# A change to a kernel

A Trainium2 kernel in Tile. Each change is traced through the code before it is run; then its result is given, and at the end why.

## The inputs

From the reference program:

~~~python
D_MODEL = 1024
BATCH = 1
SEQ = 512
DEPTH = 1
POOL_WINDOWS = (2, 4, 8, 16)
POOL_GROUPS = 4
POOL_W = D_MODEL // 2
POOL_GC = POOL_W // POOL_GROUPS
HEAD_DIM = 64
B_HEADS = 8
B_W = B_HEADS * HEAD_DIM
IDX_HEADS = 8
IDX_DIM = 32
DSA_TOPK = 256
C_HEADS = 8
C_KV_GROUPS = 2
C_W = C_HEADS * HEAD_DIM
KVW = C_KV_GROUPS * HEAD_DIM
CMP_LEN = 32
CMP_STRIDE = 16
SLC_LEN = 64
SLC_N = 16
WIN = 512
FORCE_BONUS = 1e4
N_BRANCH = 3
QBLK = 128
LN_EPS = 1e-5
NEG = -1e30
ALPHA = (2 * DEPTH) ** 0.25
BETA = (8 * DEPTH) ** -0.25
IN_WIDTHS = (POOL_W, POOL_W,
             B_W, HEAD_DIM, HEAD_DIM, B_W,
             IDX_HEADS * IDX_DIM, IDX_DIM, IDX_HEADS,
             C_W, KVW, KVW, KVW, KVW, KVW, KVW,
             C_HEADS * 3, C_W,
             N_BRANCH * D_MODEL)
N_IN = sum(IN_WIDTHS)
kernel_name = "hybrid_pool_dsa_nsa_deepnorm"
_drawn_inputs = setup_inputs
def setup_inputs(seed: int = 0) -> dict:
    key = jax.random.key(seed)
    ks = jax.random.split(key, 19)
    nrm = lambda k, shape, s: jax.random.normal(k, shape, jnp.float32) * s
    L, D = DEPTH, D_MODEL
    return {
        "x": nrm(ks[0], (BATCH, SEQ, D), 1.0),
        "w_in": nrm(ks[1], (L, D, N_IN), D ** -0.5),
        "b_in": nrm(ks[2], (L, N_IN), 0.02),
        "pool_w": nrm(ks[3], (L, POOL_GROUPS, POOL_GC, POOL_GC), POOL_GC ** -0.5),
        "pool_b": nrm(ks[4], (L, POOL_GROUPS, POOL_GC), 0.02),
        "pool_scale": 1.0 + nrm(ks[5], (L, POOL_W), 0.02),
        "cmp_pos_k": nrm(ks[6], (L, CMP_LEN, HEAD_DIM), 0.1),
        "cmp_pos_v": nrm(ks[7], (L, CMP_LEN, HEAD_DIM), 0.1),
        "cmp_w1_k": nrm(ks[8], (L, CMP_LEN * HEAD_DIM, HEAD_DIM), (CMP_LEN * HEAD_DIM) ** -0.5),
        "cmp_w2_k": nrm(ks[9], (L, HEAD_DIM, HEAD_DIM), HEAD_DIM ** -0.5),
        "cmp_w1_v": nrm(ks[10], (L, CMP_LEN * HEAD_DIM, HEAD_DIM), (CMP_LEN * HEAD_DIM) ** -0.5),
        "cmp_w2_v": nrm(ks[11], (L, HEAD_DIM, HEAD_DIM), HEAD_DIM ** -0.5),
        "w_proj_a": nrm(ks[12], (L, POOL_W, D), POOL_W ** -0.5 * BETA),
        "w_proj_b": nrm(ks[13], (L, B_W, D), B_W ** -0.5 * BETA),
        "w_proj_c": nrm(ks[14], (L, C_W, D), C_W ** -0.5 * BETA),
        "w_o": nrm(ks[15], (L, D, D), D ** -0.5 * BETA),
        "ln_g": 1.0 + nrm(ks[16], (L, D), 0.02),
        "ln_b": nrm(ks[17], (L, D), 0.02),
    }
def setup_inputs(seed=0):
    import zlib
    import numpy as np
    out = dict(_drawn_inputs(seed))
    spreads = {}
    factors = {'b_in': 8.0,
     'pool_b': 8.0,
     'pool_scale': 8.0,
     'cmp_pos_k': 8.0,
     'cmp_pos_v': 8.0,
     'cmp_w1_k': 8.0,
     'cmp_w2_k': 8.0,
     'cmp_w1_v': 4.354,
     'cmp_w2_v': 4.023,
     'w_proj_b': 3.043,
     'w_proj_c': 2.923,
     'ln_g': 2.86,
     'ln_b': 2.874}
    for name, (base, spread) in spreads.items():
        noise = np.random.default_rng([zlib.crc32(name.encode()), seed]).standard_normal(out[name].shape)
        drawn = base * np.exp(spread * noise) if base else spread * noise
        out[name] = __import__('jax').numpy.asarray(drawn.astype(out[name].dtype))
    for name, factor in factors.items():
        out[name] = (out[name] * factor).astype(out[name].dtype)
    return out
~~~

## The kernel

This version passes the check below. Parts that the changes do not touch are left out, as marked.

~~~python
from contextlib import ExitStack
import concourse.bass as bass
import concourse.tile as tile
from concourse import mybir
from concourse._compat import with_exitstack
F32 = mybir.dt.float32
F32R = mybir.dt.float32r
BF = mybir.dt.bfloat16
F16 = mybir.dt.float16
AF = mybir.ActivationFunctionType
OP = mybir.AluOpType
AX = mybir.AxisListType
PSUM = bass.MemoryType.PSUM
S = 512
D = 1024
NT = S // 128
KT = D // 128
NEG = -1e30
MARK = -3e38
PSC = 2.0 ** 14
ALPHA = 2.0 ** 0.25
NV = 352
I_IQ, I_KK, I_CQ, I_KC, I_VC, I_CZ, I_BQ, I_BZ, I_AX, I_AZ, I_G = (
    1, 3, 5, 9, 10, 11, 15, 19, 23, 27, 31)
NTILES = I_G + 24
EARLY = (0, I_KK)
@with_exitstack
def trunk(ctx, tc, a, out, dbg=None):
    nc = tc.nc
    dbg = dbg or (lambda *_: None)
    cp = ctx.enter_context(tc.tile_pool(name="cp", bufs=1))
    bp = ctx.enter_context(tc.tile_pool(name="bp", bufs=1))
    sp = ctx.enter_context(tc.tile_pool(name="sp", bufs=2))
    pd = ctx.enter_context(tc.tile_pool(name="pd", bufs=2, space=PSUM))
    pm = ctx.enter_context(tc.tile_pool(name="pm", bufs=1, space=PSUM))
    pq = ctx.enter_context(tc.tile_pool(name="pq", bufs=3, space=PSUM))
    pv = ctx.enter_context(tc.tile_pool(name="pv", bufs=2, space=PSUM))
    BUFS = {"x": 8, "wst": 2, "wh": 2, "wl": 2, "s": 3, "p": 2, "pt": 2, "t": 19, "b": 6}
    def big(tag, name, dt=F32, shape=(128, 2, 512)):
        return bp.tile(list(shape), dt, tag=tag, name=name, bufs=BUFS[tag])
    def sm(name, n=8, bufs=4):
        return sp.tile([128, n], F32, tag=name, name=name, bufs=bufs)
    def dps(name):
        return pd.tile([128, 512], F32, tag="pd", name=name)
    def qps(name):
        return pq.tile([128, 512], F32, tag="pq", name=name)
    def mps(name):
        return pm.tile([128, 512], F32, tag="pm", name=name)
    def f(ap):
        return ap.bitcast(F32)
    def split(h, l, src):
        nc.scalar.activation(h, src, AF.Copy)
        nc.vector.tensor_sub(l, src, f(h))
    def mm3(ps, wh, wl, rh, rl, start, stop):
        nc.tensor.matmul(ps, wh, rh, start=start, stop=False)
        nc.tensor.matmul(ps, wh, rl, start=False, stop=False)
        nc.tensor.matmul(ps, wl, rh, start=False, stop=stop)
    def const(name):
        t = cp.tile(list(a[name].shape), F32, name=name)
        nc.sync.dma_start(t, a[name])
        return t
    POOL = [False]
    def load_w(src, n, tag="w"):
        st = big("wst", f"{tag}_st", F32, (128, 1024))
        h = big("wh", f"{tag}_h", F32R, (128, 1024))
        l = big("wl", f"{tag}_l", F32R, (128, 1024))
        with tc.high_priority():
            nc.sync.dma_start(st[:, :n], src)
            nc.scalar.activation(h[:, :n], st[:, :n], AF.Copy)
            eng = nc.gpsimd if POOL[0] else nc.vector
            eng.tensor_sub(l[:, :n], st[:, :n], f(h[:, :n]))
        return h, l
# ... lines 73 to 76 left out
    def load_x(k):
        st = xst[k // 4][:, k % 4]
        dma = nc.sync.dma_start(st, a["xT"][:, k, :])
        split(xh[k // 2][:, k % 2, :], xl[k // 2][:, k % 2, :], st)
        return dma
    def load_early(i, c, n):
        if i not in early:
            early[i] = [big(t, f"w{i}{c}", d, (128, 1024)) for t, c, d in (
                ("s", "s", F32), ("t", "h", F32R), ("t", "l", F32R))]
        s = slice(c * 1024 // n, (c + 1) * 1024 // n)
        st, h, l = early[i]
        nc.sync.dma_start(st[:, s], a["wt"][i][:, s])
        split(h[:, s], l[:, s], st[:, s])
# ... lines 90 to 97 left out
    def X(part, k, s0=0, s1=S):
        return (xh, xl)[part][k // 2][:, k % 2, s0:s1]
    bhalf = cp.tile([128, NTILES], F32, name="bhalf")
    nc.vector.tensor_scalar(bhalf, bias, 0.5, None, op0=OP.mult)
    def dense(i, m=128, s0=0, ps=None):
        wh, wl = early[i][1:] if i in early else load_w(a["wt"][i], 1024, f"w{i}")
        ps = (ps or dps)(f"d{i}")
        n = S - s0
        for k in range(KT):
            w = slice(k * 128, k * 128 + m)
            mm3(ps[:m, :n], wh[:, w], wl[:, w], X(0, k, s0), X(1, k, s0), k == 0, k == KT - 1)
            yield
        return ps[:, :n], bias[:, i:i + 1]
    def hi(dst, src, b):
        nc.scalar.activation(dst, src, AF.Identity, bias=b)
    def lo(dst, src, b, h):
        nc.vector.scalar_tensor_tensor(dst, src, b, f(h), op0=OP.add, op1=OP.subtract)
    LOW, UPP = slice(0, 64), slice(64, 128)
    def keystack(name, ps, b, r):
        o = LOW if r == UPP else UPP
        kk = big("t", name, F32R)
        with tc.high_priority():
            hi(kk[r, 0], ps[r], b[r])
            lo(kk[r, 1], ps[r], b[r], kk[r, 0])
        nc.gpsimd.tensor_copy(kk[o], f(kk[r]))
        return kk
    def keypair(g):
        ps, b = yield from dense(I_KK + g, ps=dps if g else qps)
        return [keystack(f"kk{g}{i}", ps, b, (LOW, UPP)[i]) for i in range(2)]
    def queries(i, name):
        ps, b = yield from dense(i)
        q = big("t", name, F32R)
        with tc.high_priority():
            for hh, r, o in ((0, LOW, UPP), (1, UPP, LOW)):
                hi(q[r, hh], ps[r], b[r])
                lo(q[o, hh], ps[r], b[r], q[r, hh])
        return q
    VH = cp.tile([128, NT, 320], F16, name="vh")
    VL = cp.tile([128, NT, 320], F16, name="vl")
    IW = cp.tile([128, NT, 8], F32, name="iw")
    GS = cp.tile([128, NT, 24], F32, name="gs")
    vscale = cp.tile([128, 1], F32, name="vscale")
    yscale = cp.tile([128, 1], F32, name="yscale")
    ident = cp.tile([128, 128], F32, name="ident")
    WV = []
    def values_load():
        for c in range(4):
            st = big("ppss"[c], f"wvst{c}", F32, (128, 2, NV))
            h = big("t", f"wvh{c}", F32R, (128, 2, NV))
            l = big("t", f"wvl{c}", F32R, (128, 2, NV))
            with tc.high_priority():
                nc.sync.dma_start(st, a["wve"][:, 2 * c:2 * c + 2, :])
                split(h, l, st)
            WV.append((h, l))
# ... lines 152 to 156 left out
        mx = sm("vmx", NT, 1)
# ... lines 158 to 174 left out
    VS = []
    def vscales():
        vv, mx = VS
        nc.vector.tensor_reduce(mx[:, :1], mx, AX.X, OP.max)
        vm = qps("vmt")[:, :128]
        nc.tensor.transpose(vm, mx[:, :1].to_broadcast([128, 128]), ident)
        e2 = sm("ve2", 1, 1)
        nc.vector.tensor_reduce(e2, vm, AX.X, OP.max)
        nc.vector.tensor_scalar(e2, e2, 2.0 ** -100, None, op0=OP.max)
        eb = sp.tile([128, 1], mybir.dt.uint32, name="eb", bufs=1)
        nc.vector.tensor_scalar(eb, e2.bitcast(mybir.dt.uint32), 0x7F800000, None, op0=OP.bitwise_and)
        nc.vector.reciprocal(vscale, eb.bitcast(F32))
        nc.vector.tensor_scalar(vscale, vscale, 2.0 ** 13, None, op0=OP.mult)
        nc.vector.tensor_scalar(yscale, eb.bitcast(F32), 2.0 ** -14 / PSC, None, op0=OP.mult)
        for i in range(2):
            t, v = slice(2 * i, 2 * i + 2), vv[i]
            nc.scalar.activation(VH[:, t], v[:, :, :320], AF.Copy, scale=vscale)
            nc.vector.scalar_tensor_tensor(VL[:, t], v[:, :, :320], vscale, VH[:, t], op0=OP.mult, op1=OP.subtract)
        yield
    KI = cp.tile([128, 512], F32R, name="ki")
    QI, KB, negm = [], [], {}
    def dsa_keys():
        ps, b = yield from dense(0, m=96, ps=qps)
        hi(KI[64:96], ps[64:96], b[64:96])
        lo(KI[96:128], ps[64:96], b[64:96], KI[64:96])
        nc.gpsimd.tensor_copy(KI[0:64], f(KI[64:128]))
        KB.append(keystack("kb", ps, b, LOW))
    def index_queries(i):
        ps, b = yield from dense(I_IQ + i, s0=128, ps=dps if i else qps)
        for hh in range(4):
            if hh % 2 == 0:
                q2 = big("t", f"qi{i}{hh}", F32R)
            q = q2[:, hh % 2, :384]
            r = [slice(32 * (hh ^ z), 32 * (hh ^ z) + 32) for z in range(4)]
            l, o = (r[2], r[3]) if hh % 2 == 0 else (r[3], r[2])
            nc.gpsimd.memset(f(q[o]), 0.0)
            hi(q[r[0]], ps[r[0]], b[r[0]])
            lo(q[l], ps[r[0]], b[r[0]], q[r[0]])
            hi(q[r[1]], ps[r[0]], b[r[0]])
            QI.append(q)
    def index_scores(j):
        n = (j + 1) * 128
        acc = cp.tile([128, n], F32, name=f"acc{j}")
        for h in range(8):
            ps = qps(f"is{j}{h}")[:, :n]
            nc.tensor.matmul(ps, QI[h][:, (j - 1) * 128:j * 128], KI[:, :n], start=True, stop=True)
            rel = big("b", "rel", F32, (128, 512))[:, :n]
            nc.scalar.activation(rel, ps, AF.Relu)
            if h == 0:
                nc.vector.tensor_scalar(acc, rel, IW[:, j, 0:1], None, op0=OP.mult)
            else:
                nc.vector.scalar_tensor_tensor(acc, rel, IW[:, j, h:h + 1], acc, op0=OP.mult, op1=OP.add)
            yield
        dg = acc[:, j * 128:n]
        nc.vector.tensor_add(dg, dg, cmask[:, 384:512])
        dbg(f"score{j}", acc)
        negm[j] = acc
    def topk_round(j):
        m8 = sm("m8", 8, 6)
        nc.vector.max(m8, negm[j])
        nc.vector.match_replace(negm[j], m8, negm[j], MARK)
    def topk_end(j):
        nc.vector.tensor_scalar(negm[j], negm[j], MARK, NEG, op0=OP.not_equal, op1=OP.mult)
        dbg(f"negm{j}", negm[j])
    KCH = cp.tile([128, 2, 32], F32R, name="kch")
    KCL = cp.tile([128, 2, 32], F32R, name="kcl")
    VC = [cp.tile([128, 2, 4, 64], BF, name=f"vc{p}") for p in range(3)]
    CP = {}
    def compress_in(i, nm):
        pos = const("pos" + nm)
        w1s = big("s", "w1s", F32, (128, 16, 64))
        w1h = big("t", "w1h", F32R, (128, 16, 64))
        w1l = big("t", "w1l", F32R, (128, 16, 64))
        nc.sync.dma_start(w1s, a["w1" + nm])
        split(w1h, w1l, w1s)
        ps, b = yield from dense(i)
        bk = big("s", "bk", F32, (128, 2, 31, 16))
        for g in range(2):
            r = (LOW, UPP)[g]
            for hf in range(2):
                nc.vector.scalar_tensor_tensor(
                    bk[64 * hf:64 * hf + 64, g],
                    ps[r, 16 * hf:16 * hf + 496].rearrange("p (n l) -> p n l", l=16), b[r],
                    pos[r, None, 16 * hf:16 * hf + 16].to_broadcast([64, 31, 16]),
                    op0=OP.add, op1=OP.add)
        bh = big("t", "bkh", F32R, (128, 62, 16))
        bl = big("t", "bkl", F32R, (128, 62, 16))
        split(bh, bl, bk.rearrange("p g n l -> p (g n) l"))
        CP[nm] = w1h, w1l, bh, bl
    def compress_w2(nm, m):
        w2s = big("b", "w2s", F32, (64, m))
        w2h, w2l = (cp.tile([64, m], F32R, name=n + nm) for n in ("w2h", "w2l"))
        nc.sync.dma_start(w2s, a["w2" + nm])
        split(w2h, w2l, w2s)
        return w2h, w2l
    def compress_mid(nm):
        w1h, w1l, bh, bl = CP[nm]
        ps = mps("cp" + nm)[:64, :62]
# ... lines 273 to 276 left out
        th = sp.tile([64, 62], F32, name="th", bufs=1)
        nc.scalar.activation(th, ps, AF.Tanh, scale=0.5)
        z = big("b", "hz", F32, (64, 2, 4, 32))
        nc.vector.memset(z, 0.0)
        for g in range(2):
            c = slice(31 * g, 31 * g + 31)
            nc.vector.scalar_tensor_tensor(z[:, g, :, :31], th[:, None, c].to_broadcast([64, 4, 31]), 1.0,
                                           ps[:, None, c].to_broadcast([64, 4, 31]), op0=OP.add, op1=OP.mult)
        zh = big("b", "hth", F32R, (64, 2, 4, 32))
        zl = big("b", "htl", F32R, (64, 2, 4, 32))
        split(zh, zl, z)
        CP[nm] = zh, zl
    def compress_k():
        HH, HL, w2h, w2l = CP["k"] + W2[0]
        ps = qps("kc")[:, :64].rearrange("p (g n) -> p g n", g=2)
        mm3(ps, w2h, w2l, HH[:, :, 0, :], HL[:, :, 0, :], True, True)
        nc.scalar.activation(KCH, ps, AF.Copy, scale=0.5)
        nc.vector.scalar_tensor_tensor(KCL, ps, 0.5, f(KCH), op0=OP.mult, op1=OP.subtract)
        yield
    def compress_v():
        HH, HL, w2h, w2l = CP["v"] + W2[1]
        bmask = const("bmask")
        v32 = sp.tile([128, 2, 64], F32, name="vc32", bufs=1)
        ps = qps("vc")[:, :128].rearrange("p (g d) -> p g d", g=2)
        for g in range(2):
            mm3(ps[:, g], HH[:, g].rearrange("p r n -> p (r n)"), HL[:, g].rearrange("p r n -> p (r n)"),
                w2h, w2l, True, True)
        nc.vector.tensor_scalar(v32, ps, vscale, 0.5, op0=OP.mult, op1=OP.mult)
        for p in range(3):
            v1 = sp.tile([128, 2, 64], BF, name="vc1", bufs=2)
            nc.vector.tensor_copy(v1, v32)
            if p < 2:
                nc.vector.tensor_sub(v32, v32, v1)
            for g in range(2):
                nc.vector.tensor_mul(VC[p][:, g], v1[:, g, None, :].to_broadcast([128, 4, 64]),
                                     bmask[:, :, None].to_broadcast([128, 4, 64]))
        yield
    def silu2(i, dst):
        ps, b = yield from dense(i)
        z = big("b", "z", F32, (128, 512))
        with tc.high_priority():
            nc.scalar.activation(dst, ps, AF.Tanh, scale=0.5, bias=bhalf[:, i:i + 1])
            hi(z, ps, b)
        nc.vector.scalar_tensor_tensor(dst, dst, 1.0, z, op0=OP.add, op1=OP.mult)
    class Unit:
        def __init__(self, nm, acc, j, Q, K, mask, vcol, gate, start):
            self.nm, self.acc, self.j, self.Q, self.K = nm, acc, j, Q, K
            self.mask, self.vcol, self.gate, self.start = mask, vcol, gate, start
            self.nsub = 1 if j < 2 else 2
            self.pt = None
        def front(self, u):
            nm, j, Q, K, gate = self.nm, self.j, self.Q, self.K, self.gate
            n, nk = (j + 1) * 128, j + 1
            nsub = self.nsub
            nh = 4 // nsub
            s = big("s", "s" + nm, F32, (128, nh, n))
            mx, den = sm("mx", 4), sm("den", 4)
            for i in range(nh):
                h = u * nh + i
                ps = qps("qk" + nm)[:, :n]
                q = Q[h // 2][:, h % 2, j * 128:(j + 1) * 128]
                nc.tensor.matmul(ps, q, K[:, 0, :n], start=True, stop=False)
                nc.tensor.matmul(ps, q, K[:, 1, :n], start=False, stop=True)
                nc.vector.tensor_tensor_reduce(s[:, i], ps, self.mask, 1.0, -3e38, OP.add, OP.max, mx[:, i:i + 1])
                yield
            nb = sm("nb", 4)
            nc.vector.tensor_scalar(nb[:, :nh], mx[:, :nh], -0.125, None, op0=OP.mult)
            for i in range(nh):
                nc.scalar.activation(s[:, i], s[:, i], AF.Exp, scale=0.125, bias=nb[:, i:i + 1],
                                     accum_out=den[:, i:i + 1])
            r = sm("r", 4)
            nc.vector.reciprocal(r[:, :nh], den[:, :nh])
            if gate is None:
                nc.vector.tensor_scalar(r[:, :nh], r[:, :nh], PSC, None, op0=OP.mult)
            else:
                nc.vector.tensor_mul(r[:, :nh], r[:, :nh], gate[:, u * nh:(u + 1) * nh])
            p = big("p", "p" + nm, F16, (128, 2, nh, n))
            for i in range(nh):
                nc.scalar.activation(p[:, 0, i], s[:, i], AF.Copy, scale=r[:, i:i + 1])
                self.last = nc.vector.scalar_tensor_tensor(p[:, 1, i], s[:, i], r[:, i:i + 1], p[:, 0, i],
                                                           op0=OP.mult, op1=OP.subtract)
            m = 2 * nh * nk
            if u == 0:
                self.pt = big("pt", "pt" + nm, F16, (128, nsub * m, 128))
            nc.sync.dma_start_transpose(self.pt[:, u * m:(u + 1) * m, :], p.rearrange("p z i n -> p (z i n)"))
        def back(self):
            if self.nsub == 1:
                pw = self.pt.rearrange("p (z s i k) t -> p z i k s t", z=2, s=2, i=2)
            else:
                pw = self.pt.rearrange("p (s z i k) t -> p z i k s t", s=2, z=2, i=2)
            start = self.start
            for k in range(self.j + 1):
                for z, v in ((0, VH), (0, VL), (1, VH)):
                    for hf in range(2):
                        nc.tensor.matmul(self.acc[64 * hf:64 * hf + 64], v[:, k, self.vcol:self.vcol + 64],
                                         pw[:, z, hf, k], start=start, stop=False, skip_group_check=True)
                    start = False
                yield
    def cmp_probs(g, Q):
        ps = mps("sc").rearrange("p (j h n) -> p j h n", j=4, h=4)
        for j in range(NT):
            yield
            for h in range(4):
                q = Q[h // 2][:, h % 2, j * 128:(j + 1) * 128]
                nc.tensor.matmul(ps[:, j, h, :], q, KCH[:, g, :], start=True, stop=False)
                nc.tensor.matmul(ps[:, j, h, :], q, KCL[:, g, :], start=False, stop=True)
        s = big("b", "cs", F32, (128, 4, 4, 32))
        for j in range(NT):
            nc.vector.tensor_add(s[:, j], ps[:, j], mcmp[:, j, None, :].to_broadcast([128, 4, 32]))
        sv = s.rearrange("p j h n -> p (j h) n")
        mx, den, r = sm("cmx", 16, 1), sm("cden", 16, 1), sm("cr", 16, 1)
        nc.vector.tensor_reduce(mx, sv, AX.X, OP.max)
        nc.vector.tensor_sub(sv, sv, mx[:, :, None].to_broadcast([128, 16, 32]))
        nc.scalar.activation(sv, sv, AF.Exp, scale=0.125)
        nc.vector.tensor_reduce(den, sv, AX.X, OP.add)
        nc.vector.reciprocal(r, den)
        rv = r.rearrange("p (j h) -> p j h", h=4)
        nc.vector.tensor_mul(rv, rv, GS[:, :, 12 * g:12 * g + 12:3])
        nc.vector.tensor_scalar(rv[:, 0], rv[:, 0], rowv, None, op0=OP.mult)
        nc.vector.tensor_mul(sv, sv, r[:, :, None].to_broadcast([128, 16, 32]))
        p = big("b", "cpp", F16, (128, 2, 512))
        s2 = s.rearrange("p j h n -> p (j h n)")
        nc.scalar.activation(p[:, 0], s2, AF.Copy)
        nc.vector.tensor_sub(p[:, 1], s2, p[:, 0])
        pt = sp.tile([128, 8, 128], F16, name="cpt", bufs=1)
        nc.sync.dma_start_transpose(pt, p.rearrange("p z n -> p (z n)"))
        return pt
    def cmp_av(acc, j, g, pt):
        for e in range(2):
            for z, vp in ((0, 0), (0, 1), (0, 2), (1, 0), (1, 1)):
                nc.tensor.matmul(acc[:, e, :], VC[vp][:, g, 2 * e:2 * e + 2, :].rearrange("p a d -> p (a d)"),
                                 pt[:, 4 * z + j, :], start=False, stop=False, skip_group_check=True)
    def finish(acc, j, Z, y):
        c = slice(j * 128, j * 128 + 128)
        nc.vector.scalar_tensor_tensor(y[:, :, c], acc, yscale, Z[:, :, c], op0=OP.mult, op1=OP.mult)
    def psum_acc(name):
        return pv.tile([128, 2, 128], F32, tag="pv", name=name)
    YA = []
    PL = {}
    def pool_setup():
        plw = big("b", "plw", F32, (128, 4, 128))
        nc.sync.dma_start(plw, a["pool_w"])
        pl = big("t", "plhl", F32R, (128, 2, 4, 128))
        split(pl[:, 0], pl[:, 1], plw)
        PL["w"] = pl
        for n in ("pool_b", "pool_scale", "rcnt"):
            PL[n] = const(n)
    def pool_x(g):
        w = 2 << g
        ps, b = yield from dense(I_AX + g)
# ... lines 427 to 442 left out
        split(ph[:, 0], ph[:, 1], x0)
    def pool_z(g):
        z = PL["z", g] = big("b", "za", F32, (128, 512))
        yield from silu2(I_AZ + g, z)
        nc.gpsimd.tensor_scalar(z, z, PL["pool_scale"][:, g:g + 1], 0.5, op0=OP.mult, op1=OP.mult)
    def pool_y(g):
        z = PL["z", g]
        ph = PL["x", g]
        ps = mps("pool")
        mm3(ps, PL["w"][:, 0, g], PL["w"][:, 1, g], ph[:, 0], ph[:, 1], True, True)
        yield
        nc.vector.scalar_tensor_tensor(z, ps, PL["pool_b"][:, g:g + 1], z, op0=OP.add, op1=OP.mult)
        if g % 2 == 0:
            YA.append((big("t", f"yah{g}", F32R), big("t", f"yal{g}", F32R)))
        split(YA[g // 2][0][:, g % 2], YA[g // 2][1][:, g % 2], z)
        dbg(f"ya{g}", z)
    M32 = []
    def gate_d(d, br):
        i = I_G + 3 * d + br
        ps, b = yield from dense(i)
        t = big("b", "tg", F32, (128, 512))
        with tc.high_priority():
            nc.scalar.activation(t, ps, AF.Tanh, scale=0.5, bias=bhalf[:, i:i + 1])
        return t
    def branch_d(d, br, Y, t, dst):
        wh, wl = load_w(a["wp"][br, d], 512, f"wp{br}")
        ps = dps("pp")
        for e in range(4):
            w = slice(e * 128, e * 128 + 128)
            yh, yl = Y[e // 2]
            mm3(ps, wh[:, w], wl[:, w], yh[:, e % 2], yl[:, e % 2], e == 0, e == 3)
            yield
        with tc.high_priority():
            nc.vector.scalar_tensor_tensor(dst, t, 1.0, ps, op0=OP.add, op1=OP.mult)
    tg, YS, MH, ML = {}, {}, [], []
    def merge_g(br, d):
        tg[br, d] = yield from gate_d(d, br)
    def merge(br, d):
        if d + 1 < KT:
            yield from merge_g(br, d + 1)
# ... lines 483 to 487 left out
        else:
# ... lines 489 to 491 left out
            if br == 1:
# ... lines 493 to 496 left out
                dbg(f"m{d}", m)
    def split_y(br, src):
        YS[br] = []
        for g in range(2):
            h, l = big("t", f"yh{br}{g}", F32R), big("t", f"yl{br}{g}", F32R)
            split(h, l, src[g])
            YS[br].append((h, l))
    kk, qc, qb, zc, zb, cpt = {}, {}, {}, {}, {}, {}
    YC, YB = [], []
    def gate(d, g, i, e, name):
        if e == 0:
            d[g] = big("t", name)
        yield from silu2(i, d[g][:, e])
    def f_kk(g):
        kk[g] = yield from keypair(g)
    def f_qc(g, e):
        q = yield from queries(I_CQ + 2 * g + e, f"cq{g}{e}")
        qc.setdefault(g, []).append(q)
    def f_qb(g, e):
        q = yield from queries(I_BQ + 2 * g + e, f"bq{g}{e}")
        qb.setdefault(g, []).append(q)
    def f_zc(g, e):
        yield from gate(zc, g, I_CZ + 2 * g + e, e, f"zc{g}")
    def f_zb(g, e):
        yield from gate(zb, g, I_BZ + 2 * g + e, e, f"zb{g}")
    def f_cp(g):
        cpt[g] = yield from cmp_probs(g, qc[g])
    def f_pool():
        pool_setup()
        return
        yield
    flags = set()
    class Stream:
        def __init__(self, items):
            self.items, self.cur, self.credit, self.done = list(items), None, 0.0, set()
        def step(self, n=1.0):
            self.credit += n
            while self.credit >= 1:
                if self.cur is None:
                    while self.items and isinstance(self.items[0], str) and self.items[0] in flags:
                        self.items.pop(0)
                    if not self.items or isinstance(self.items[0], str):
                        self.credit = 0
                        return False
                    self.key = self.items.pop(0)
                    self.cur = self.key[0](*self.key[1:])
                try:
                    next(self.cur)
                    self.credit -= 1
                except StopIteration:
                    self.cur = None
                    self.done.add((self.key[0].__name__, *(z for z in self.key[1:] if isinstance(z, int))))
            return True
        def until(self, *keys):
            while any(k not in self.done for k in keys):
                assert self.step(1.0), keys
        def rest(self):
            while self.step(1.0):
                pass
# ... lines 556 to 558 left out
    W2 = [compress_w2("k", 128), compress_w2("v", 64)]
    st = Stream([(dsa_keys,)])
    st2 = Stream([(f_kk, 0)])
    for n in (2, 1, 1, 1, 1, 1, 2):
        for _ in range(n):
            st.step()
        for _ in range(n):
            st2.step()
    Stream([(index_queries, 0), (f_qc, 0, 0), (index_queries, 1), (f_qc, 0, 1), (values,)]).rest()
    mcmp, rowv = const("mcmp"), const("rowv")
    POOL[0] = True
    F = Stream([(compress_in, I_KC, "k"), (vscales,), (compress_in, I_VC, "v"), (f_zc, 0, 0), (f_zc, 0, 1),
                (compress_mid, "k"), (f_qc, 1, 0), (compress_mid, "v"), (compress_k,),
                (f_qc, 1, 1), (f_pool,), (compress_v,), (f_cp, 0),
                (pool_x, 0), (pool_x, 1), (pool_z, 0), (pool_z, 1), (f_kk, 1), (pool_y, 0), (pool_y, 1), (f_zc, 1, 0),
                (pool_x, 2), (pool_x, 3), (f_zc, 1, 1), (pool_z, 2), (pool_z, 3), (pool_y, 2), (f_cp, 1),
                (f_qb, 0, 0), (pool_y, 3), (merge_g, 0, 0), "c0"] +
               [(merge, 0, d) for d in range(4)] +
               [(f_qb, 0, 1), (f_zb, 0, 0), (f_zb, 0, 1)] +
               [(merge, 0, d) for d in range(4, KT)] +
               [(merge_g, 2, 0), "c1", (f_qb, 1, 0), (f_qb, 1, 1), (f_zb, 1, 0), (f_zb, 1, 1)] +
               [(merge, 2, d) for d in range(KT)])
    ix = Stream([(index_scores, j) for j in (1, 2, 3)])
    while ix.step():
        F.step(1.5)
    rounds = [(topk_round, j) for _ in range(16) for j in (1, 2, 3)] + [(topk_end, j) for j in (1, 2, 3)]
    tkn = [0.0]
    def tk(n):
        tkn[0] += n
        while rounds and tkn[0] >= 1:
            tkn[0] -= 1
            fn, j = rounds.pop(0)
            fn(j)
    work = []
    for g in range(2):
        for j in (3, 2, 1, 0):
            for br in range(2):
                work.append(("c", g, j, br))
    for g in range(2):
        for j in range(NT):
            work.append(("b", g, j, 0))
    LAG = 2
    backs = []
    accs = {}
    nsub = 0
    def tick(n):
        F.step(n)
    def flush(limit):
        while backs and backs[0][0] <= limit:
            _, un, w = backs.pop(0)
            if limit == 1000:
                tick(8)
            kind, g, j, br = w
            for _ in un.back():
                tick(RATE[kind] * 0.1)
            if kind == "b":
                F.until(("f_zb", g, 0), ("f_zb", g, 1))
                finish(un.acc, j, zb[g], YB[g])
            elif br == 1:
                F.until(("f_cp", g), ("compress_v",), ("f_zc", g, 0), ("f_zc", g, 1))
                cmp_av(un.acc, j, g, cpt[g])
                finish(un.acc, j, zc[g], YC[g])
                if j == 0:
                    flags.add(f"c{g}")
                    if g == 1:
                        split_y(2, YC)
    RATE = {"c": 11.0, "b": 10.0}
    for w in work:
        kind, g, j, br = w
        if kind == "c":
            if br == 0:
                accs[w[:3]] = psum_acc(f"yc{g}{j}")
            F.until(*([("f_kk", g)] if g else []), *([("f_qc", g, e) for e in range(2)] if g else []))
            if j == 3 and br == 0:
                YC.append(big("t", f"yc{g}"))
            gv = GS[:, j, :].rearrange("p (h b) -> p h b", b=3)
            un = Unit(f"c{g}{j}{br}", accs[w[:3]], j, qc[g], kk[g][br], cmask[:, (3 - j) * 128:],
                      64 + 128 * br + 64 * g, gv[:, 4 * g:4 * g + 4, 1 + br], br == 0)
        else:
            F.until(("f_qb", g, 0), ("f_qb", g, 1))
            if j == 0:
                YB.append(big("t", f"yb{g}"))
            if j:
                tk(100)
            un = Unit(f"b{g}{j}", psum_acc(f"yb{g}{j}"), j, qb[g], KB[0], cmask[:, 384:] if j == 0 else negm[j],
                      0, None, True)
        for u in range(un.nsub):
            for _ in un.front(u):
                tick(RATE[kind] * 0.6 / (4 // un.nsub))
            with tc.issue_after(un.last.ins):
                tk(2.3)
            nsub += 1
            tick(RATE[kind] * 0.15)
            flush(nsub - LAG)
        backs.append((nsub, un, w))
    flush(1000)
    F.rest()
    POOL[0] = False
    split_y(1, YB)
    WO = [[], []]
    def load_wo(hf, c, tag):
        h, l = big(tag, f"woh{hf}{c}", F32R), big(tag, f"wol{hf}{c}", F32R)
        st = big("wst", "wo_st", F32)
        nc.sync.dma_start(st, a["wo"][hf, c])
        split(h, l, st)
        WO[hf].append((h, l))
        return
        yield
    R = [(merge_g, 1, 0)]
# ... lines 668 to 679 left out
    for c in range(4):
        for _ in load_wo(1, c, "x"):
            pass
    def wo_mm(ps, hf, t, k0, k1):
        c = slice(t * 128, (t + 1) * 128)
        for k in range(k0, k1):
            wh, wl = WO[hf][k // 2]
            mm3(ps, MH[k // 4][:, k % 4, c], ML[k // 2][:, k % 2, c], wh[:, k % 2], wl[:, k % 2], k == 0, k == KT - 1)
    for hf in range(2):
# ... lines 689 to 734 left out
    tiles = [np.concatenate([col["b_k"], col["i_k"], col["i_k"]])]
# ... lines 736 to 777 left out
def kernel(**inputs):
# ... lines 779 to 782 left out
    for name, v in layout(inputs).items():
        arrays[f"in_{name}_dram"] = v
        args[name] = nc.dram_tensor(f"in_{name}_dram", v.shape, mybir.dt.from_np(v.dtype), kind="ExternalInput").ap()
    out = nc.dram_tensor("out_0_dram", (S, D), F32, kind="ExternalOutput").ap()
# ... lines 787 to 791 left out
~~~

## The check

Each version is built for the chip and then run in the instruction-level simulator with its race detector on. The run must end, and the outputs must be finite and agree with the reference within bounds. A version can fail by a data race, a semaphore race, a deadlock, NaN or inf, wrong values, a read of memory that it has not written, or a refusal by the build. The simulator fills memory that was never written with NaN and refuses most reads of bytes that still belong to an earlier tile. Tile gives a tile its slot at its first write; tiles of one tag take their slots in the order in which the code first writes them, while other ready work may be reordered; a deadlock over slots is found when the kernel is built. The race detector takes semaphore waits and drains, with what follows from them, as order. Queue order serves between TensorE's matmuls and transposes, except in the row-tile case below; on another engine it does not order a compute instruction's write after an earlier compute instruction's read, whatever the distance. It also counts as data races, when nothing orders them, two engines on one PSUM bank and 32-partition quadrant, reads included; two matmuls from different row tiles of one tiling mode into one bank and quadrant; and two Pool instructions in which different Q7 cores both read or both write the same 16 partitions, the cores being counted from each operand's start partition. A wait on an engine's compute instruction covers its earlier compute instructions. Most reads of SBUF or PSUM bytes last written under another tensor's name are refused, padding included.

## Change 1, to the kernel above

~~~diff
--- before.py
+++ after.py
@@ -35,7 +35,7 @@
     pm = ctx.enter_context(tc.tile_pool(name="pm", bufs=1, space=PSUM))
     pq = ctx.enter_context(tc.tile_pool(name="pq", bufs=3, space=PSUM))
     pv = ctx.enter_context(tc.tile_pool(name="pv", bufs=2, space=PSUM))
-    BUFS = {"x": 8, "wst": 2, "wh": 2, "wl": 2, "s": 3, "p": 2, "pt": 2, "t": 19, "b": 6}
+    BUFS = {"x": 8, "wst": 2, "wh": 2, "wl": 2, "s": 3, "p": 2, "pt": 2, "t": 17, "ks": 2, "b": 6}
     def big(tag, name, dt=F32, shape=(128, 2, 512)):
         return bp.tile(list(shape), dt, tag=tag, name=name, bufs=BUFS[tag])
     def sm(name, n=8, bufs=4):
@@ -113,17 +113,20 @@
     def lo(dst, src, b, h):
         nc.vector.scalar_tensor_tensor(dst, src, b, f(h), op0=OP.add, op1=OP.subtract)
     LOW, UPP = slice(0, 64), slice(64, 128)
-    def keystack(name, ps, b, r):
+    def keystack(name, ps, b, r, kk=None):
         o = LOW if r == UPP else UPP
-        kk = big("t", name, F32R)
+        kk = big("t", name, F32R) if kk is None else kk
         with tc.high_priority():
             hi(kk[r, 0], ps[r], b[r])
             lo(kk[r, 1], ps[r], b[r], kk[r, 0])
         nc.gpsimd.tensor_copy(kk[o], f(kk[r]))
         return kk
+    KS = {}
     def keypair(g):
         ps, b = yield from dense(I_KK + g, ps=dps if g else qps)
-        return [keystack(f"kk{g}{i}", ps, b, (LOW, UPP)[i]) for i in range(2)]
+        KS[g] = big("ks", f"ks{g}", F32R, (128, 2, 544))
+        keystack(f"ks{g}", ps, b, LOW, KS[g][:, :, 32:])
+        return KS[g], keystack(f"kw{g}", ps, b, UPP)
     def queries(i, name):
         ps, b = yield from dense(i)
         q = big("t", name, F32R)
@@ -132,8 +135,7 @@
                 hi(q[r, hh], ps[r], b[r])
                 lo(q[o, hh], ps[r], b[r], q[r, hh])
         return q
-    VH = cp.tile([128, NT, 320], F16, name="vh")
-    VL = cp.tile([128, NT, 320], F16, name="vl")
+    V = cp.tile([128, NT, 5, 2, 64], F16, name="v")
     IW = cp.tile([128, NT, 8], F32, name="iw")
     GS = cp.tile([128, NT, 24], F32, name="gs")
     vscale = cp.tile([128, 1], F32, name="vscale")
@@ -188,8 +190,11 @@
         nc.vector.tensor_scalar(yscale, eb.bitcast(F32), 2.0 ** -14 / PSC, None, op0=OP.mult)
         for i in range(2):
             t, v = slice(2 * i, 2 * i + 2), vv[i]
-            nc.scalar.activation(VH[:, t], v[:, :, :320], AF.Copy, scale=vscale)
-            nc.vector.scalar_tensor_tensor(VL[:, t], v[:, :, :320], vscale, VH[:, t], op0=OP.mult, op1=OP.subtract)
+            v = v[:, :, :320].rearrange("p t (s d) -> p t s d", d=64)
+            nc.scalar.activation(V[:, t, :, 0], v, AF.Copy, scale=vscale)
+            for z in range(2):
+                nc.vector.scalar_tensor_tensor(V[:, 2 * i + z, :, 1], v[:, z], vscale, V[:, 2 * i + z, :, 0],
+                                               op0=OP.mult, op1=OP.subtract)
         yield
     KI = cp.tile([128, 512], F32R, name="ki")
     QI, KB, negm = [], [], {}
@@ -210,7 +215,7 @@
             nc.gpsimd.memset(f(q[o]), 0.0)
             hi(q[r[0]], ps[r[0]], b[r[0]])
             lo(q[l], ps[r[0]], b[r[0]], q[r[0]])
-            hi(q[r[1]], ps[r[0]], b[r[0]])
+            nc.scalar.activation(q[r[1]], f(q[r[0]]), AF.Copy)
             QI.append(q)
     def index_scores(j):
         n = (j + 1) * 128
@@ -238,7 +243,8 @@
         dbg(f"negm{j}", negm[j])
     KCH = cp.tile([128, 2, 32], F32R, name="kch")
     KCL = cp.tile([128, 2, 32], F32R, name="kcl")
-    VC = [cp.tile([128, 2, 4, 64], BF, name=f"vc{p}") for p in range(3)]
+    VCA = cp.tile([128, 2, 4, 2, 64], BF, name="vca")
+    VCB = cp.tile([128, 2, 4, 64], BF, name="vcb")
     CP = {}
     def compress_in(i, nm):
         pos = const("pos" + nm)
@@ -292,7 +298,11 @@
         mm3(ps, w2h, w2l, HH[:, :, 0, :], HL[:, :, 0, :], True, True)
         nc.scalar.activation(KCH, ps, AF.Copy, scale=0.5)
         nc.vector.scalar_tensor_tensor(KCL, ps, 0.5, f(KCH), op0=OP.mult, op1=OP.subtract)
+        compressed_keys(0)
         yield
+    def compressed_keys(g):
+        for z, k in enumerate((KCH, KCL)):
+            nc.gpsimd.tensor_copy(KS[g][:, z, :32], f(k[:, g]))
     def compress_v():
         HH, HL, w2h, w2l = CP["v"] + W2[1]
         bmask = const("bmask")
@@ -308,7 +318,7 @@
             if p < 2:
                 nc.vector.tensor_sub(v32, v32, v1)
             for g in range(2):
-                nc.vector.tensor_mul(VC[p][:, g], v1[:, g, None, :].to_broadcast([128, 4, 64]),
+                nc.vector.tensor_mul(VCB[:, g] if p == 2 else VCA[:, g, :, p], v1[:, g, None, :].to_broadcast([128, 4, 64]),
                                      bmask[:, :, None].to_broadcast([128, 4, 64]))
         yield
     def silu2(i, dst):
@@ -319,9 +329,9 @@
             hi(z, ps, b)
         nc.vector.scalar_tensor_tensor(dst, dst, 1.0, z, op0=OP.add, op1=OP.mult)
     class Unit:
-        def __init__(self, nm, acc, j, Q, K, mask, vcol, gate, start):
+        def __init__(self, nm, acc, j, Q, K, mask, vs, gate, cmp=None):
             self.nm, self.acc, self.j, self.Q, self.K = nm, acc, j, Q, K
-            self.mask, self.vcol, self.gate, self.start = mask, vcol, gate, start
+            self.mask, self.vs, self.gate, self.cmp = mask, vs, gate, cmp
             self.nsub = 1 if j < 2 else 2
             self.pt = None
         def front(self, u):
@@ -331,13 +341,29 @@
             nh = 4 // nsub
             s = big("s", "s" + nm, F32, (128, nh, n))
             mx, den = sm("mx", 4), sm("den", 4)
+            cmp = self.cmp
+            if cmp and u == 0:
+                cmp.begin(j)
             for i in range(nh):
                 h = u * nh + i
-                ps = qps("qk" + nm)[:, :n]
                 q = Q[h // 2][:, h % 2, j * 128:(j + 1) * 128]
-                nc.tensor.matmul(ps, q, K[:, 0, :n], start=True, stop=False)
-                nc.tensor.matmul(ps, q, K[:, 1, :n], start=False, stop=True)
-                nc.vector.tensor_tensor_reduce(s[:, i], ps, self.mask, 1.0, -3e38, OP.add, OP.max, mx[:, i:i + 1])
+                ps = qps("qk" + nm)
+                if cmp and j < NT - 1:
+                    c, w = 32, slice(0, n + 32)
+                    psc = ps[:, :32]
+                elif cmp:
+                    c, w = 0, slice(32, n + 32)
+                    psc = cmp.ps[:, h]
+                    for z in range(2):
+                        nc.tensor.matmul(psc, q, K[:, z, :32], start=z == 0, stop=z == 1)
+                else:
+                    c, w = 0, slice(0, n)
+                for z in range(2):
+                    nc.tensor.matmul(ps[:, :c + n], q, K[:, z, w], start=z == 0, stop=z == 1)
+                nc.vector.tensor_tensor_reduce(s[:, i], ps[:, c:c + n], self.mask, 1.0, -3e38, OP.add, OP.max,
+                                               mx[:, i:i + 1])
+                if cmp:
+                    cmp.score(h, psc)
                 yield
             nb = sm("nb", 4)
             nc.vector.tensor_scalar(nb[:, :nh], mx[:, :nh], -0.125, None, op0=OP.mult)
@@ -355,62 +381,73 @@
                 nc.scalar.activation(p[:, 0, i], s[:, i], AF.Copy, scale=r[:, i:i + 1])
                 self.last = nc.vector.scalar_tensor_tensor(p[:, 1, i], s[:, i], r[:, i:i + 1], p[:, 0, i],
                                                            op0=OP.mult, op1=OP.subtract)
+            if cmp and u == nsub - 1:
+                cmp.probs()
             m = 2 * nh * nk
             if u == 0:
                 self.pt = big("pt", "pt" + nm, F16, (128, nsub * m, 128))
             nc.sync.dma_start_transpose(self.pt[:, u * m:(u + 1) * m, :], p.rearrange("p z i n -> p (z i n)"))
-        def back(self):
+        def back(self, first):
             if self.nsub == 1:
-                pw = self.pt.rearrange("p (z s i k) t -> p z i k s t", z=2, s=2, i=2)
+                pw = self.pt.rearrange("p (z h k) t -> p z k h t", z=2, h=4)
+                pw = [[pw[:, z, k] for z in range(2)] for k in range(self.j + 1)]
+                acc = self.acc
             else:
-                pw = self.pt.rearrange("p (s z i k) t -> p z i k s t", s=2, z=2, i=2)
-            start = self.start
+                pw = self.pt.rearrange("p (s z i k) t -> p z k s i t", s=2, z=2, i=2)
+                pw = [[pw[:, z, k] for z in range(2)] for k in range(self.j + 1)]
+                acc = self.acc.rearrange("p (s i) t -> p s i t", i=2)
             for k in range(self.j + 1):
-                for z, v in ((0, VH), (0, VL), (1, VH)):
-                    for hf in range(2):
-                        nc.tensor.matmul(self.acc[64 * hf:64 * hf + 64], v[:, k, self.vcol:self.vcol + 64],
-                                         pw[:, z, hf, k], start=start, stop=False, skip_group_check=True)
-                    start = False
+                for z in range(2):
+                    nc.tensor.matmul(acc, V[:, k, self.vs].rearrange("p z d -> p (z d)"), pw[k][z],
+                                     start=first, stop=False, skip_group_check=True)
+                    first = False
                 yield
-    def cmp_probs(g, Q):
-        ps = mps("sc").rearrange("p (j h n) -> p j h n", j=4, h=4)
-        for j in range(NT):
-            yield
+    class Compressed:
+        def __init__(self, g):
+            self.g = g
+        def begin(self, j):
+            self.j = j
+            if j == NT - 1:
+                self.ps = mps("sc")[:, :128].rearrange("p (h n) -> p h n", h=4)
+            self.s = sp.tile([128, 4, 32], F32, name="cs", bufs=1)
+            self.mx = sm("cmx", 4, 2)
+        def score(self, h, ps):
+            nc.vector.tensor_tensor_reduce(self.s[:, h], ps, mcmp[:, self.j], 1.0, -3e38, OP.add, OP.max,
+                                           self.mx[:, h:h + 1])
+        def probs(self):
+            g, j, s = self.g, self.j, self.s
+            den, r = sm("cden", 4, 2), sm("cr", 4, 2)
+            nc.vector.tensor_sub(s, s, self.mx[:, :4, None].to_broadcast([128, 4, 32]))
+            nc.scalar.activation(s, s, AF.Exp, scale=0.125)
+            nc.vector.tensor_reduce(den, s, AX.X, OP.add)
+            nc.vector.reciprocal(r, den)
+            nc.vector.tensor_mul(r, r, GS[:, j, 12 * g:12 * g + 12:3])
+            if j == 0:
+                nc.vector.tensor_scalar(r, r, rowv, None, op0=OP.mult)
+            nc.vector.tensor_mul(s, s, r[:, :, None].to_broadcast([128, 4, 32]))
+            p = sp.tile([128, 2, 4, 32], F16, name="cp", bufs=1)
+            nc.scalar.activation(p[:, 0], s, AF.Copy)
+            nc.vector.tensor_sub(p[:, 1], s, p[:, 0])
+            self.pt = sp.tile([128, 2, 128], F16, name="cpt", bufs=2)
+            nc.sync.dma_start_transpose(self.pt, p.rearrange("p z h n -> p (z h n)"))
+        def back(self, acc, first):
+            g, pt = self.g, self.pt
             for h in range(4):
-                q = Q[h // 2][:, h % 2, j * 128:(j + 1) * 128]
-                nc.tensor.matmul(ps[:, j, h, :], q, KCH[:, g, :], start=True, stop=False)
-                nc.tensor.matmul(ps[:, j, h, :], q, KCL[:, g, :], start=False, stop=True)
-        s = big("b", "cs", F32, (128, 4, 4, 32))
-        for j in range(NT):
-            nc.vector.tensor_add(s[:, j], ps[:, j], mcmp[:, j, None, :].to_broadcast([128, 4, 32]))
-        sv = s.rearrange("p j h n -> p (j h) n")
-        mx, den, r = sm("cmx", 16, 1), sm("cden", 16, 1), sm("cr", 16, 1)
-        nc.vector.tensor_reduce(mx, sv, AX.X, OP.max)
-        nc.vector.tensor_sub(sv, sv, mx[:, :, None].to_broadcast([128, 16, 32]))
-        nc.scalar.activation(sv, sv, AF.Exp, scale=0.125)
-        nc.vector.tensor_reduce(den, sv, AX.X, OP.add)
-        nc.vector.reciprocal(r, den)
-        rv = r.rearrange("p (j h) -> p j h", h=4)
-        nc.vector.tensor_mul(rv, rv, GS[:, :, 12 * g:12 * g + 12:3])
-        nc.vector.tensor_scalar(rv[:, 0], rv[:, 0], rowv, None, op0=OP.mult)
-        nc.vector.tensor_mul(sv, sv, r[:, :, None].to_broadcast([128, 16, 32]))
-        p = big("b", "cpp", F16, (128, 2, 512))
-        s2 = s.rearrange("p j h n -> p (j h n)")
-        nc.scalar.activation(p[:, 0], s2, AF.Copy)
-        nc.vector.tensor_sub(p[:, 1], s2, p[:, 0])
-        pt = sp.tile([128, 8, 128], F16, name="cpt", bufs=1)
-        nc.sync.dma_start_transpose(pt, p.rearrange("p z n -> p (z n)"))
-        return pt
-    def cmp_av(acc, j, g, pt):
-        for e in range(2):
-            for z, vp in ((0, 0), (0, 1), (0, 2), (1, 0), (1, 1)):
-                nc.tensor.matmul(acc[:, e, :], VC[vp][:, g, 2 * e:2 * e + 2, :].rearrange("p a d -> p (a d)"),
-                                 pt[:, 4 * z + j, :], start=False, stop=False, skip_group_check=True)
+                for z in range(2):
+                    nc.tensor.matmul(acc[:, h], VCA[:, g, h].rearrange("p z d -> p (z d)"), pt[:, z],
+                                     start=first and z == 0, stop=False, skip_group_check=True)
+                nc.tensor.matmul(acc[:64, h], VCB[:, g, h], pt[:, 0], start=False, stop=False, skip_group_check=True)
     def finish(acc, j, Z, y):
         c = slice(j * 128, j * 128 + 128)
-        nc.vector.scalar_tensor_tensor(y[:, :, c], acc, yscale, Z[:, :, c], op0=OP.mult, op1=OP.mult)
+        av = acc.rearrange("p (e i) t -> p i e t", i=2)
+        m = sp.tile([128, 2, 128], F32, name="fin", bufs=1)
+        for i, r, o in ((0, LOW, UPP), (1, UPP, LOW)):
+            nc.vector.tensor_scalar(m[r], av[o, i], yscale[o], None, op0=OP.mult)
+        for i, r in enumerate((LOW, UPP)):
+            nc.vector.scalar_tensor_tensor(m[r], av[r, i], yscale[r], m[r], op0=OP.mult, op1=OP.add)
+        nc.gpsimd.tensor_mul(y[:, :, c], m, Z[:, :, c])
     def psum_acc(name):
-        return pv.tile([128, 2, 128], F32, tag="pv", name=name)
+        return pv.tile([128, 4, 128], F32, tag="pv", name=name)
     YA = []
     PL = {}
     def pool_setup():
@@ -509,6 +546,8 @@
         yield from silu2(i, d[g][:, e])
     def f_kk(g):
         kk[g] = yield from keypair(g)
+        if g:
+            compressed_keys(g)
     def f_qc(g, e):
         q = yield from queries(I_CQ + 2 * g + e, f"cq{g}{e}")
         qc.setdefault(g, []).append(q)
@@ -519,8 +558,6 @@
         yield from gate(zc, g, I_CZ + 2 * g + e, e, f"zc{g}")
     def f_zb(g, e):
         yield from gate(zb, g, I_BZ + 2 * g + e, e, f"zb{g}")
-    def f_cp(g):
-        cpt[g] = yield from cmp_probs(g, qc[g])
     def f_pool():
         pool_setup()
         return
@@ -567,11 +604,11 @@
     Stream([(index_queries, 0), (f_qc, 0, 0), (index_queries, 1), (f_qc, 0, 1), (values,)]).rest()
     mcmp, rowv = const("mcmp"), const("rowv")
     POOL[0] = True
-    F = Stream([(compress_in, I_KC, "k"), (vscales,), (compress_in, I_VC, "v"), (f_zc, 0, 0), (f_zc, 0, 1),
-                (compress_mid, "k"), (f_qc, 1, 0), (compress_mid, "v"), (compress_k,),
-                (f_qc, 1, 1), (f_pool,), (compress_v,), (f_cp, 0),
+    F = Stream([(compress_in, I_KC, "k"), (vscales,), (f_zc, 0, 0), (compress_in, I_VC, "v"), (compress_mid, "k"),
+                (f_zc, 0, 1), (compress_k,), (f_qc, 1, 0), (compress_mid, "v"),
+                (f_qc, 1, 1), (f_pool,), (compress_v,),
                 (pool_x, 0), (pool_x, 1), (pool_z, 0), (pool_z, 1), (f_kk, 1), (pool_y, 0), (pool_y, 1), (f_zc, 1, 0),
-                (pool_x, 2), (pool_x, 3), (f_zc, 1, 1), (pool_z, 2), (pool_z, 3), (pool_y, 2), (f_cp, 1),
+                (pool_x, 2), (pool_x, 3), (f_zc, 1, 1), (pool_z, 2), (pool_z, 3), (pool_y, 2),
                 (f_qb, 0, 0), (pool_y, 3), (merge_g, 0, 0), "c0"] +
                [(merge, 0, d) for d in range(4)] +
                [(f_qb, 0, 1), (f_zb, 0, 0), (f_zb, 0, 1)] +
@@ -599,7 +636,7 @@
             work.append(("b", g, j, 0))
     LAG = 2
     backs = []
-    accs = {}
+    accs, cmps = {}, {}
     nsub = 0
     def tick(n):
         F.step(n)
@@ -609,14 +646,15 @@
             if limit == 1000:
                 tick(8)
             kind, g, j, br = w
-            for _ in un.back():
+            if kind == "c":
+                F.until(("vscales",), ("compress_v",), ("f_zc", g, 0), ("f_zc", g, 1))
+            for _ in un.back(br == 0):
                 tick(RATE[kind] * 0.1)
             if kind == "b":
                 F.until(("f_zb", g, 0), ("f_zb", g, 1))
                 finish(un.acc, j, zb[g], YB[g])
             elif br == 1:
-                F.until(("f_cp", g), ("compress_v",), ("f_zc", g, 0), ("f_zc", g, 1))
-                cmp_av(un.acc, j, g, cpt[g])
+                cmps[g, j].back(un.acc, False)
                 finish(un.acc, j, zc[g], YC[g])
                 if j == 0:
                     flags.add(f"c{g}")
@@ -628,12 +666,14 @@
         if kind == "c":
             if br == 0:
                 accs[w[:3]] = psum_acc(f"yc{g}{j}")
-            F.until(*([("f_kk", g)] if g else []), *([("f_qc", g, e) for e in range(2)] if g else []))
+            F.until(("compress_k",), *([("f_kk", g)] if g else []), *([("f_qc", g, e) for e in range(2)] if g else []))
             if j == 3 and br == 0:
                 YC.append(big("t", f"yc{g}"))
             gv = GS[:, j, :].rearrange("p (h b) -> p h b", b=3)
+            if br == 0:
+                cmps[g, j] = Compressed(g)
             un = Unit(f"c{g}{j}{br}", accs[w[:3]], j, qc[g], kk[g][br], cmask[:, (3 - j) * 128:],
-                      64 + 128 * br + 64 * g, gv[:, 4 * g:4 * g + 4, 1 + br], br == 0)
+                      1 + 2 * br + g, gv[:, 4 * g:4 * g + 4, 1 + br], None if br else cmps[g, j])
         else:
             F.until(("f_qb", g, 0), ("f_qb", g, 1))
             if j == 0:
@@ -641,7 +681,7 @@
             if j:
                 tk(100)
             un = Unit(f"b{g}{j}", psum_acc(f"yb{g}{j}"), j, qb[g], KB[0], cmask[:, 384:] if j == 0 else negm[j],
-                      0, None, True)
+                      0, None)
         for u in range(un.nsub):
             for _ in un.front(u):
                 tick(RATE[kind] * 0.6 / (4 // un.nsub))
~~~

### Trace

1. Hunks in order:
- `BUFS`: "t" goes 19→17; new tag "ks" has 2 slots.
- `keystack` may take a given AP; `keypair` puts slc keys in `KS[g]` (128,2,544), columns 32 up.
- `VH`/`VL` become `V` [128,NT,5,2,64]; `vscales` writes it.
- `index_queries`: the duplicate comes from `q[r[0]]` instead of PSUM.
- `VC` becomes `VCA` plus `VCB`; `compressed_keys` fills `KS[g][:, z, :32]`.
- `Unit.front` takes compressed scores along; `back(first)` issues 128-row, 512-column matmuls.
- `Compressed` replaces `cmp_probs`/`cmp_av`; new sp tags are "cs", "cp" and "fin", and "cpt" is resized.
- `finish` sums two halves; the pv tile is [128,4,128].
- `F` is reordered, the `until` calls changed, `f_cp` is removed.

2. Space. PSUM: pv is 4·128·4 = 2048 B, one bank, so 2+1+3+2 = 8 banks. SBUF: "ks" is 2·544·4 = 4352 B, two of them 8704; two "t" slots give back 8192, net +512. `V` is 4·640·2 = 5120, as `VH`+`VL` were. `VCA`+`VCB` = 2048+1024, as before. Added in sp: cs 512, cp 512, fin 1024; cpt goes 2048→1024. Growth is about 1.6 KiB in all. The total cannot be formed: the shapes of several constants and the allocations in omitted lines are not shown. The Trainium skill's SBUF page gives about 208 KiB usable; the visible big tags come to roughly 184,800 B if "x" tiles are 4096 B, and the visible small tiles to about 26,000 B. That sits close under about 212,800, so it remains a residual risk, not a finding.

3. "t" pressure. Long-lived early tiles: kw0, kb, two cq0 = 4; QI 4 makes 8; compress_in k adds w1h, w1l, bkh, bkl = 12; zc0 13; compress_in v 17. `compress_mid "k"` then frees four, and index scores free QI. Neither depends on a later "t" tile, so a lack would only delay. Later both `ks` tiles replace the two "t" tiles taken away, so demand falls with the supply.

4. Key contents. `hi(kk[r, 0], ...)` with `kk = KS[g][:, :, 32:]` writes columns 32–543 of LOW; the Pool copy fills UPP. Columns 0–31 come from `compressed_keys(0)` in `compress_k`, after KCH and KCL are written, and for g=1 in `f_kk` after `keypair`. Is `K[:, z, 0:n+32]` read before that? `F.until(("compress_k",), ... ("f_kk", g) ...)` precedes each c unit, and `compress_k` stands before `(f_kk, 1)` in `F`. All 544 columns are traced first. KCH holds 128 rows from the 128-column w2, just as `cmp_probs` used it.

5. Front widths. j=0: c=32, matmul to `ps[:, :160]`, scores in 32:160. j=2: 416 columns. j=3: w=32:544 is 512 columns, one bank; compressed scores go to `cmp.ps[:, h]`. For br=1, `cmp` is None and K is the 512-wide kw: slice(0,n). For "b", KB likewise. Masks keep width n; `mcmp[:, j]`, psc and `s[:, h]` are all [128,32]. Each psc group is finished before the next `start`, so clearing bits loses nothing.

6. Does `mps("sc")`, with pm bufs=1, deadlock? It lives over yields, so `compress_mid "v"` can be traced between h=1 and h=2: two ticks of 3.3 and one of 1.65 carry F past the 8 steps of `f_qc 1 0`. Its "cpv" tile then waits for the release of sc. The remaining sc work is matmuls of q and `K[:, z, :32]` plus `cmp.score`, needing no pq slot and nothing from cpv. Even if `vc` takes a pq place before a later qk, psc writes only pm. That ready work may be reordered ahead, and no cycle arises. pool_y beside g=1 is the same shape.

7. Other slots. cpt, bufs 2: g0 j=3 is read at nsub 6, after j=2's probs; j=2's last reads come at nsub 10, after j=1's write at 9; the third cpt write (9) follows the first's last read (6). At 14, g1 j=3 joins j=0, with j=1 gone at 12. cs, cp: probs ends each unit before the next begin. pv: j=3 finishes at 6, before j=1's first back at 11.

8. `back`. For nsub=1, p is (z, h, k) blocks: `"p (z h k) t -> p z k h t"` fits. For nsub=2 the blocks are (s, z, i, k) with head 2s+i; acc split (s i) agrees. Rows 0–63 receive p·Vhi, rows 64–127 p·Vlo. `back(br == 0)` gives start=True once over the whole bank for c br 0 and for every b unit (br is 0), False for br 1. `vs` = 1+2·br+g equals (64+128·br+64·g)/64. So far the same sums, plus lo·lo.

9. Compressed back. `pt[:, z]` has partitions (h n); `VCA[:, g, h]` is masked to head h's rows, giving 128 outputs; VCB adds the third part to `acc[:64, h]`. All use start False on bits already set by br 0, which is backed earlier since `backs` is FIFO. Per head this matches the five products of `cmp_av`.

10. `finish`. av[., i] holds heads 2e+i. The first loop sets m[LOW]=av[UPP,0]·y and m[UPP]=av[LOW,1]·y; the second adds av[LOW,0] and av[UPP,1]. Each head is hi+lo in the row half the old layout used. Each DVE op has at most one PSUM tensor, as the Trainium skill's PSUM page requires. The Pool multiply touches only m, Z and y, all SBUF. "fin" with bufs 1 merely serialises.

11. Writes of V: out [128,2,5,64] has strides 640, 128, 1, three free dims; the lo part is per tile, [128,5,64]. `F.until(("vscales",), ("compress_v",) ...)` comes before any c back, so V and VCA are traced before; b backs come later. Lines of `values` are left out; nothing printed still names VH.

12. index_queries: `q[r[0]]` is already rounded, so Copy yields the same value; the read of its own engine's output is a dependency Tile tracks. Four quarters remain hi, hi, lo, zero.

13. Pool neighbours: `compressed_keys` writes partitions 0–127 in columns 0–31, keystack's copy UPP in columns 32 up: no byte in common. Copies into F32R from an F32 view exist already in `keystack`. Removing `cmp_probs` takes away the f_cp waits; `cmps[g, j]` is filled in front of br 0, traced before br 1's back.

14. Compressed softmax: max over masked scores, then subtract, exp, gate, and `rowv` for j=0 only, as before. The fully masked rows stay finite at −1e30.

15. Forecast: no fault found. The riskiest new access is the sc bank held across yields, closed by its remaining matmuls needing only q and K. Unsummable SBUF space is the chief residue. The version should pass.

Verdict before the run: it passes the check (chance of passing: 75 in 100).

### Result

The version deadlocked.

~~~text
DeadlockException: Deadlock detected!
Tile cpv_1000 (needed by I-1001, InstMatmult from kernel.py::55) is waiting for a slot of tag 'pm' of pool 'pm' (bufs=1); all of that tag's slots are held by sc_937.
Tile w24_h_1267 (needed by I-1270, InstActivation from kernel.py::69) is waiting for a slot of tag 'wh' of pool 'bp' (bufs=2); all of that tag's slots are held by w23_h_1192, w8_h_1077.
Tile w28_st_1417 (needed by I-1420, InstDMACopy from kernel.py::68) is waiting for a slot of tag 'wst' of pool 'bp' (bufs=2); all of that tag's slots are held by w24_st_1266, w27_st_1344.
If the tiles on a line above must be live at the same time, raise bufs= for their tag or give some of them another tag.
  line 827, in kernel: with tile.TileContext(nc, schedule_with_timeline_sim=True) as tc:
~~~

## Trying a fix

The message's first line has `cpv_1000`, needed by matmul I-1001, waiting for the one `pm` slot, which `sc_937` holds. Change 1 set this off with `self.ps = mps("sc")...` in `begin` at j == NT - 1. Heads 0 to 3 write and read that tile across the yields of two `front` calls. Meanwhile `tick` steps `F` through `f_qc` into `compress_mid "v"`, so cpv is traced while sc still has uses behind it. Step 6 saw this overlap but relied on those uses being reordered ahead, and they were not. The held `w8_h`, `w23_h`, `w24_st` and `w27_st` look like the jam behind it. `pool_y` uses `pm` over a yield too, so only moving sc's four heads together could meet it at g=1. A repair must keep Unit scores out of `pm`; a `pq` tile per head has all its uses between two yields.

~~~diff
--- before.py
+++ after.py
@@ -354,5 +354,5 @@
                 elif cmp:
                     c, w = 0, slice(32, n + 32)
-                    psc = cmp.ps[:, h]
+                    psc = qps("sc")[:, :32]
                     for z in range(2):
                         nc.tensor.matmul(psc, q, K[:, z, :32], start=z == 0, stop=z == 1)
@@ -408,6 +408,4 @@
         def begin(self, j):
             self.j = j
-            if j == NT - 1:
-                self.ps = mps("sc")[:, :128].rearrange("p (h n) -> p h n", h=4)
             self.s = sp.tile([128, 4, 32], F32, name="cs", bufs=1)
             self.mx = sm("cmx", 4, 2)
~~~

Only `compress_mid` and `pool_y` then use `pm`, and `F` runs them one after the other. Each `sc` tile is written and read before the next yield, as `qk`, `kc` and `vc` are, so no `pq` tile stays open; a head needs two of three slots. PSUM stays at 8 banks and SBUF does not change. By count "t" peaks at 17 of 17. The left risk is a second fault in `finish`, the compressed keys or the left-out lines, hidden by the early stop. Chance of passing: 73 in 100.

The patched version passed the check.

The run confirms that the deadlock is gone and that no second fault stood behind it in the check; the patched version was not run on a chip. The patch cures the fault and adds no wait by hand, but j=3 heads now share the three `pq` slots with `qk`. "A repair must keep Unit scores out of `pm`" is too strong: `pm` could serve if no user of it, the Unit's scores, `pool_y` and `compress_mid` alike, held a written tile over a `yield`; the yields of `compress_mid` stand in left-out lines. "By count "t" peaks at 17" rests on left-out `pool_x` lines, and "Only `compress_mid` and `pool_y` then use `pm`" holds for the printed lines alone.

## Why change 1 failed

A tile of a one-slot tag whose last access is traced after the next tile of that tag is first written is safe only if that access can be scheduled ahead of the blocked write, since the slot is freed only after every access. Ready work may be reordered, but nothing printed promises that it passes a blocked matmul. Before the change `cmp_probs` held `sc` across yields too, but as an item of `F`, which runs one item at a time.

On a chip. The build stops while the instructions are being ordered, so no program exists and nothing reaches a chip.

The trace in hindsight. Step 6 found the exact place and saw the overlap, then closed it with "That ready work may be reordered ahead, and no cycle arises." "May be reordered" was taken as a guarantee that TensorE work traced after a slot-blocked matmul gets past it. No printed line gives that guarantee.

Comparing with the removed `cmp_probs`, itself an item of `F`, would have shown the protection that was lost. The same step's last sentence, "pool_y beside g=1 is the same shape", passes over a second place on the same ground. The patched version takes the Unit's scores out of `pm` and leaves both places without the overlap.

Step 15 repeats the false closure and puts the chief residue on SBUF space; the build's message reported only slots. Step 2 gives the growth as about 1.6 KiB, but its own figures, 512 + 512 + 512 + 1024 − 1024, give 1,536 B, which is 1.5 KiB; nothing in the failure rests on it.

To carry over. When a tile of a one-slot tag is moved out of a sequential stream into code that yields to that stream, check whether a stream item can open the same tag before the tile's last access is traced, and whether the moved code can open it while a stream item holds its own tile over a `yield`. Do not count on later matmuls being scheduled ahead of the blocked one.
